# A change to a kernel

A Trainium2 kernel in raw Bass. Each change is traced through the code before it is run; then its result is given, and at the end why.

## The inputs

From the reference program:

~~~python
D_MODEL = 2048
BATCH = 1
SEQ = 512
DEPTH = 2
DEC_BATCH = 8
DEC_SEQ = 8
PAST_LEN = 1024
PAGE_SIZE = 128
N_A_LAYERS = DEPTH // 2
N_B_LAYERS = DEPTH - N_A_LAYERS
D_CONV = D_MODEL
CONV_WIDTH = 3
N_HEADS = 16
Q_LORA_RANK = 512
KV_LORA_RANK = 512
QK_NOPE_DIM = 128
QK_ROPE_DIM = 64
V_HEAD_DIM = 128
D_ATTN = N_HEADS * V_HEAD_DIM
SOFTMAX_SCALE = (QK_NOPE_DIM + QK_ROPE_DIM) ** -0.5
ROPE_THETA = 10000.0
RMS_EPS = 1e-6
Q_BLOCK = 128
kernel_name = "yoco_shortconv_mla_step"
_drawn_inputs = setup_inputs
def setup_inputs(seed: int = 0) -> dict:
    key = jax.random.key(seed)
    ks = jax.random.split(key, 26)
    f32 = jnp.float32
    n_pages = PAST_LEN // PAGE_SIZE
    n_used = DEC_BATCH * n_pages
    n_pool = n_used + max(1, n_used // 4)
    nrm = lambda k, shape, s: jax.random.normal(k, shape, f32) * s
    page_table = jax.random.permutation(ks[0], n_pool)[:n_used].reshape(DEC_BATCH, n_pages).astype(jnp.int32)
    return {
        'x_prompt': nrm(ks[1], (BATCH, SEQ, D_MODEL), 1.0),
        'x_sample': nrm(ks[2], (DEC_BATCH, DEC_SEQ, D_MODEL), 1.0),
        'state_conv': nrm(ks[3], (N_A_LAYERS, DEC_BATCH, CONV_WIDTH - 1, D_CONV), 1.0),
        'cache_ckv': nrm(ks[4], (n_pool, PAGE_SIZE, KV_LORA_RANK), 1.0),
        'cache_kpe': nrm(ks[5], (n_pool, PAGE_SIZE, QK_ROPE_DIM), 1.0),
        'page_table': page_table,
        'c_prompt': nrm(ks[6], (BATCH, D_MODEL), 1.0),
        'c_sample': nrm(ks[7], (DEC_BATCH, D_MODEL), 1.0),
        'w_ada': nrm(ks[8], (DEPTH, D_MODEL, 3 * D_MODEL), 0.5 * D_MODEL ** -0.5),
        'b_ada': nrm(ks[9], (DEPTH, 3 * D_MODEL), 0.02),
        'g_pre': 1.0 + nrm(ks[10], (DEPTH, D_MODEL), 0.02),
        'g_post': 1.0 + nrm(ks[11], (DEPTH, D_MODEL), 0.02),
        'conv_w_in': nrm(ks[12], (N_A_LAYERS, D_MODEL, 4 * D_CONV), D_MODEL ** -0.5),
        'conv_w': nrm(ks[13], (N_A_LAYERS, CONV_WIDTH, D_CONV), CONV_WIDTH ** -0.5),
        'conv_w_out': nrm(ks[14], (N_A_LAYERS, D_CONV, D_MODEL), D_CONV ** -0.5),
        'kv_g_in': 1.0 + nrm(ks[15], (D_MODEL,), 0.02),
        'kv_w_down': nrm(ks[16], (D_MODEL, KV_LORA_RANK + QK_ROPE_DIM), D_MODEL ** -0.5),
        'kv_g_latent': 1.0 + nrm(ks[17], (KV_LORA_RANK,), 0.02),
        'kv_w_up': nrm(ks[18], (KV_LORA_RANK, N_HEADS, QK_NOPE_DIM + V_HEAD_DIM), KV_LORA_RANK ** -0.5),
        'mla_w_in': nrm(ks[19], (N_B_LAYERS, D_MODEL, Q_LORA_RANK + D_ATTN), D_MODEL ** -0.5),
        'mla_g_q': 1.0 + nrm(ks[20], (N_B_LAYERS, Q_LORA_RANK), 0.02),
        'mla_w_uq': nrm(ks[21], (N_B_LAYERS, Q_LORA_RANK, N_HEADS * (QK_NOPE_DIM + QK_ROPE_DIM)), Q_LORA_RANK ** -0.5),
        'mla_w_out': nrm(ks[22], (N_B_LAYERS, D_ATTN, D_MODEL), D_ATTN ** -0.5),
    }
def setup_inputs(seed=0):
    import zlib
    import numpy as np
    out = dict(_drawn_inputs(seed))
    spreads = {}
    factors = {'g_post': 7.071, 'kv_g_in': 2.749, 'kv_g_latent': 2.977, 'mla_g_q': 8.0}
    for name, (base, spread) in spreads.items():
        noise = np.random.default_rng([zlib.crc32(name.encode()), seed]).standard_normal(out[name].shape)
        drawn = base * np.exp(spread * noise) if base else spread * noise
        out[name] = __import__('jax').numpy.asarray(drawn.astype(out[name].dtype))
    for name, factor in factors.items():
        out[name] = (out[name] * factor).astype(out[name].dtype)
    return out
~~~

## The kernel

This version passes the check below. Parts that the changes do not touch are left out, as marked.

~~~python
from contextlib import ExitStack
import numpy as np
import concourse.bass as bass
from concourse import mybir
F32 = mybir.dt.float32
F32R = mybir.dt.float32r
I32 = mybir.dt.int32
ALU = mybir.AluOpType
ACT = mybir.ActivationFunctionType
AX = mybir.AxisListType
P = 128
D = 2048
KT = D // P
TP = 512
NB, NS = 8, 8
TS = NB * NS
T = TP + TS
HALF = T // 2
H = 16
R = 512
CT = R // P
NOPE, ROPE, VD = 128, 64, 128
RH = ROPE // 2
PAST, PAGE = 1024, 128
NPG = PAST // PAGE
POOL_PAGES = 80
BEGUN = 1
SCALE = (NOPE + ROPE) ** -0.5
EPS = 1e-6
NEG = -1e30
G = 4
QT = TP // P
SO_BEGUN = G
CH = 1024
CH3 = 2 * 3 * P
NM = NB + 1
# ... lines 37 to 49 left out
PGT = CT * P + PAGE
PGW = PGT + R
_C = {}
# ... lines 53 to 56 left out
    _C[_name] = (_n, _w)
    _n += _w
SMALL = _n
class Chunk:
# ... lines 61 to 64 left out
    def at(self, d=0):
        return self.c + d if self.i is None else self.i * self.k + (self.c + d)
    @property
    def slot(self):
        return self.c % 2
# ... lines 70 to 76 stand in the diff
        ctx.enter_context(nc.sbuf_tensor("arena", [P, arena_floats], F32))
        top = [0]
        def at(name, off, shape, dt=F32):
            n = int(np.prod(shape[1:]))
            assert off + n <= arena_floats, (name, off + n)
            return nc.alloc_sbuf_tensor_at(name, shape, dt, offset=base + 4 * off)
        def place(n):
            off = top[0]
            top[0] += (n + 7) // 8 * 8
            assert top[0] <= arena_floats, top[0]
            return off
        def sem(name):
            return ctx.enter_context(nc.semaphore(name))
        xo = place(KT * T)
# ... lines 91 to 103 stand in the diff
        ADA_FIRST = at("ada_first_ring", bo + KT * T - 4 * CH, [P, 4, CH])
        WR = at("w_raw", place(2 * CH), [P, 2, CH])
        WH = at("w_hi", place(2 * CH), [P, 2, CH], F32R)
        WL = at("w_lo", place(2 * CH), [P, 2, CH], F32R)
        po = place(2 * KT * T)
        OH = at("operand_hi", po, [P, KT * T], F32R)
# ... lines 110 to 121 stand in the diff
        QS = at("q_batch", po + 11008, [P, CT * P + P])
        WV = at("wv_ring", po, [P, G, CT * VD])
        ao = place(4 * CH)
        ADA_RING = at("ada_ring", ao, [P, 4, CH])
        COS = at("cos", ao, [P, T])
# ... lines 127 to 135 stand in the diff
        MX = at("row_stats", place(24), [P, 24])
        PTB = at("page_ids", place(NB * NPG), [1, NB * NPG], I32)
        ro = place(T)
        R0 = at("rstd0", ro, [P, T])
        uo = place(TP + 8 + NB * (NS + 2))
# ... lines 141 to 155 stand in the diff
            return SM[:, o + lo:o + (w if n is None else lo + n)]
        ident = small("ident")
        def pair(p, rows=P):
            return PS[0:rows, 2 * p:2 * p + 2, 0:HALF]
        def halves(ap):
            return ap.rearrange("p (a n) -> p a n", a=2)
        def toks(ap):
            return ap.rearrange("p (b t) -> p b t", b=NB)
# ... lines 164 to 181 left out
        h1_raw, h1_hi, h1_ready = sem("h1_raw"), sem("h1_hi"), sem("h1_ready")
        ckv_ready, kpe_ready = sem("ckv_ready"), sem("kpe_ready")
# ... lines 184 to 195 stand in the diff
        str_done, spt_v, spt_a, spv_done, ols_ready, olt_done, olt_evac = (
            sem(n) for n in ("str_done", "spt_v", "spt_a", "spv_done", "ols_ready", "olt_done", "olt_evac"))
# ... lines 198 to 204 left out
        dve_step = sem("dve_step")
        stored = sem("stored")
        block = ctx.enter_context(nc.Block())
        @block.sync
        def _(sp):
            def load_w(n, width=CH):
                if n.i is not None or n.c >= 2:
                    sp.wait_ge(w_lo_ready, n.at(-1))
                src = wstream[bass.ds(n.at(), 1), :, 0:width].rearrange("a p n -> p (a n)")
                sp.dma_start(WR[:, n.slot, 0:width], src).then_inc(raw_landed[n.slot], 16)
            def load_ada(blk, j, dst, landed):
                src = adastream[bass.ds(blk, 1), bass.ds(j, 1), :, :].rearrange("a b p n -> p (a b n)")
# ... lines 217 to 253 left out
            sp.dma_start(COS[:, :], cos_in).then_inc(rope_landed, 16)
            sp.dma_start(SIN[:, :], sin_in).then_inc(rope_landed, 16)
            sp.wait_ge(gate_done, KT)
            sp.dma_start(cst_out, CST[:, :]).then_inc(stored, 16)
# ... lines 258 to 260 left out
            for n in range(W_KV + 2, W_MLA + 2):
                load_w(Chunk(n))
                if n == W_MLA:
                    sp.wait_ge(x1_ready, KT)
                    sp.dma_start(x1_park, X[:, :]).then_inc(x_parked, 16)
            with sp.Fori(0, (W_ROPE - W_MLA) // 2) as i:
                for k in range(2):
                    load_w(Chunk(W_MLA + 2 + k, 2, i))
# ... lines 269 to 300 stand in the diff
            with sp.Fori(0, H // G - 1) as g:
                group_loads(g, Chunk(W_GRP + 2, 6, g), False)
            group_loads(H // G - 1, Chunk(W_GRP + 2 + 6 * (H // G - 1)), True)
            sp.wait_ge(qlat_done, H)
# ... lines 305 to 311 stand in the diff
            def load_wv(h, s):
                sp.dma_start(WV[:, s, :], wv_in[bass.ds(h, 1), :, :].rearrange("a p n -> p (a n)")).then_inc(wv_landed[s], 16)
            sp.wait_ge(new_done, NB)
# ... lines 315 to 320 left out
            sp.wait_ge(olt_evac, NB + BEGUN)
            sp.dma_start(X[:, :], x1_park).then_inc(x1_back, 16)
# ... lines 323 to 325 left out
            for kt in range(KT):
                pooled = len([t for t in ON_POOL if t <= kt])
                if kt in ON_POOL:
                    sp.wait_ge(yout_pool, pooled)
# ... lines 330 to 336 stand in the diff
                pool.wait_ge(w_hi_ready, n.at(1))
                pool.tensor_tensor(WL[:, n.slot, 0:width], WR[:, n.slot, 0:width], WH[:, n.slot, 0:width].bitcast(F32),
                                   ALU.subtract).then_inc(w_lo_ready, 1)
# ... lines 340 to 351 left out
            def add(n):
# ... lines 353 to 362 left out
        def _(pe):
# ... lines 364 to 504 left out
            pe.wait_ge(qn_ready, CT)
            for g in range(H // G):
                n = Chunk(W_ROPE + g)
                if g >= 2:
                    pe.wait_ge(rope_evac, g - 1)
                pe.wait_ge(w_hi_ready, n.at(1))
                for w in (WH, WL):
                    if w is WL:
                        pe.wait_ge(w_lo_ready, n.at(1))
                    for k in range(CT):
                        for p in range(2):
                            for a in range(2):
                                for x in (QNH, QNL) if w is WH else (QNH,):
                                    last = pe.matmul(PS[:, 4 * (g % 2) + 2 * p + a, 0:HALF],
                                                     w[:, n.slot, k * 256 + p * P:k * 256 + (p + 1) * P],
                                                     x[:, k * T + a * HALF:k * T + (a + 1) * HALF],
                                                     start=(w is WH and k == 0 and x is QNH),
                                                     stop=(w is WL and k == CT - 1))
# ... lines 523 to 529 stand in the diff
                    pe.wait_ge(w_hi_ready, nn.at(1))
# ... lines 531 to 569 left out
                def sample_queries(j):
                    pe.wait_ge(exp_done, g * 16 + (4 * (G - 1) + j + 1))
# ... lines 572 to 616 stand in the diff
                        s += w
                    last.then_inc(pv_done, 1)
                pe.wait_ge(qlat_evac, g * G + BEGUN)
                query_tiles(n, 0)
# ... lines 621 to 656 stand in the diff
                for j in range(NPG):
                    last = pe.transpose(PS[:, 4 + j // 4, (j % 4) * P:(j % 4 + 1) * P], PRS[:, j * P:(j + 1) * P], ident)
# ... lines 659 to 661 left out
                pe.transpose(PS[0:NS, 6, 0:P], PRS[:, PAST:PAST + NS], ident).then_inc(str_done, 1)
            def sample_values(b, last=False):
# ... lines 664 to 666 left out
                if last:
                    pe.wait_ge(last_landed, 16 * NPG)
                else:
                    pe.wait_ge(nat_landed, b * (16 * NPG) + 16 * NPG)
                for j in range(NPG):
                    pe.matmul(PS[:, 7, :], PTS[:, j * P:(j + 1) * P], (NAT_LAST if last else NAT)[:, j, :], start=(j == 0), stop=False)
                pe.matmul(PS[:, 7, :], PTN[:, :], CKN[:, :], start=False, stop=True).then_inc(spv_done, 1)
# ... lines 674 to 704 left out
        def _(act):
# ... lines 706 to 755 left out
            def project_out(w0, s, ahead):
                def body(i, n, split):
                    for j in range(2):
# ... lines 759 to 765 left out
                        dst = B1[:, bass.ds(i * (2 * T) + j * T, T)]
# ... lines 767 to 809 left out
            with act.Fori(0, CT // 2) as i:
                n = Chunk(W_MLA + 2, 4, i)
                for j in range(2):
                    round_w(n + 2 * j)
                    round_w(n + (2 * j + 1))
                    act.wait_ge(qa_sq_used[j], i + BEGUN)
                    act.activation(halves(TT[j][:, :]), pair(j), ACT.Square).then_inc(qa_sq[j], 1)
                    act.activation(halves(QA[:, bass.ds(i * (2 * T) + j * T, T)]), pair(j), ACT.Copy).then_inc(qa_evac[j], 1)
            def gate_tiles(i, n):
                for j in range(2):
                    round_w(n + 2 * j)
                    round_w(n + (2 * j + 1))
                    dst = B1[:, bass.ds(i * (2 * T) + j * T, T)]
                    act.activation(halves(dst), pair(j), ACT.Silu).then_inc(z1_evac[j], 1)
            gate_tiles(0, Chunk(W_MLA + 2 * CT + 2))
            root(5)
            for k in range(CT):
                act.wait_ge(qn_raw, k + 1)
                act.activation(QNH[:, k * T:(k + 1) * T], QA[:, k * T:(k + 1) * T], ACT.Copy).then_inc(qn_hi, 1)
            with act.Fori(1, H // 2) as i:
                gate_tiles(i, Chunk(W_MLA + 2 * CT + 2, 4, i))
# ... lines 831 to 872 stand in the diff
                if not first:
                    act.wait_ge(str_done, b * 3)
                act.activation(PRS[:, 0:6 * P].rearrange("p (a n) -> p a n", a=2), PS[:, 0:2, 0:3 * P], ACT.Exp,
                               bias=MX[:, 4:5], scale=SCALE, accum_out=MX[:, 8:9])
                act.activation(PRS[:, 6 * P:PAST], PS[:, 2, 0:2 * P], ACT.Exp, bias=MX[:, 4:5], scale=SCALE,
                               accum_out=MX[:, 9:10])
                act.activation(PRS[:, PAST:PAST + NS], MX[:, 16:24], ACT.Exp, bias=MX[:, 4:5], scale=SCALE,
                               accum_out=MX[:, 10:11]).then_inc(s_exp, 1)
            def sample_probs(b):
                act.wait_ge(str_done, b * 3 + 2)
                act.activation(PTS[:, 4 * P:8 * P], PS[:, 5, :], ACT.Copy).then_inc(spt_a, 1)
            def sample_out(b):
                act.wait_ge(s_norm, b + 1)
                act.wait_ge(spv_done, b + 1)
                act.activation(OLS[:, :], PS[:, 7, :], ACT.Copy, scale=MX[:, 12:13]).then_inc(ols_ready, 1)
# ... lines 888 to 899 left out
        def _(dve):
            steps = [0, None]
            def step(ins):
                ins.then_inc(dve_step, 1)
                steps[0] += 1
                if steps[1] is None:
                    dve.wait_ge(dve_step, steps[0])
                else:
                    i, per, first = steps[1]
                    dve.wait_ge(dve_step, (i - first) * per + steps[0] if first else i * per + steps[0])
            def copy(out, in_):
                return dve.tensor_scalar(out, in_, 1.0, None, ALU.mult)
            def loop(first, end, per, body):
                before = steps[0]
                with dve.Fori(first, end) as i:
                    steps[1] = (i, per, first)
                    body(i)
                    assert steps[0] == before + per, (steps[0] - before, per)
                    steps[1] = None
                steps[0] = before + per * (end - first)
# ... lines 920 to 980 left out
            def conv(m):
# ... lines 982 to 985 left out
                so = _C["state"][0]
# ... lines 987 to 1031 left out
            def residual(r, which, s, before, ready, end=None):
                for j in range(2):
                    dve.wait_ge(s["scaled"][j], KT // 2)
                def add(n):
# ... lines 1036 to 1083 left out
            dve.tensor_tensor(halves(KPE[0:ROPE, :]), pair(2, ROPE), halves(R0[0:ROPE, :]), ALU.mult).then_inc(kv_evac, 1)
# ... lines 1085 to 1090 left out
            for t in range(CT):
                c = CKV[:, t * T:(t + 1) * T]
                dve.scalar_tensor_tensor(out=c, in0=c, scalar=small("glat", t, 1), in1=R1[:, :],
                                         op0=ALU.mult, op1=ALU.mult).then_inc(ckv_ready, 1)
            step(dve.tensor_tensor(ACC[0:RH, :], KPE[RH:ROPE, :], SIN[RH:ROPE, :], ALU.mult))
            step(dve.tensor_tensor(ACC[RH:ROPE, :], KPE[0:RH, :], SIN[0:RH, :], ALU.mult))
# ... lines 1097 to 1103 stand in the diff
                    dve.wait_ge(qa_sq[j], i + 1)
                    dve.tensor_tensor(ACC[:, :], ACC[:, :], TT[j][:, :], ALU.add).then_inc(qa_sq_used[j], 1)
                    dve.wait_ge(qa_sq_used[j], i + 1 + BEGUN)
            loop(0, CT // 2, 0, qa_squares)
            rstd(5, R)
            for j in range(2):
                dve.wait_ge(qa_evac[j], CT // 2 + BEGUN)
            for k in range(CT):
                c = QA[:, k * T:(k + 1) * T]
                dve.scalar_tensor_tensor(out=c, in0=c, scalar=small("gq", k, 1), in1=R0[:, :],
                                         op0=ALU.mult, op1=ALU.mult).then_inc(qn_raw, 1)
            for k in range(CT):
                c = slice(k * T, (k + 1) * T)
                dve.wait_ge(qn_hi, k + 1)
                dve.tensor_tensor(QNL[:, c], QA[:, c], QNH[:, c].bitcast(F32), ALU.subtract).then_inc(qn_ready, 1)
            for k in range(CT):
# ... lines 1120 to 1140 stand in the diff
                        dve.wait_ge(score_done, g * 16 + (4 * j + i + 1))
                        if j:
# ... lines 1143 to 1192 stand in the diff
                dve.tensor_reduce(MX[:, 0:1], PS[:, 0:2, 0:3 * P], AX.XY, ALU.max)
                dve.tensor_reduce(MX[:, 1:2], PS[:, 2, 0:2 * P], AX.X, ALU.max)
                step(dve.tensor_reduce(MX[:, 2:3], MX[:, 16:24], AX.X, ALU.max))
                step(dve.tensor_reduce(MX[:, 3:4], MX[:, 0:3], AX.X, ALU.max))
                dve.tensor_scalar(MX[:, 4:5], MX[:, 3:4], -SCALE, None, ALU.mult).then_inc(s_bias, 1)
            def sample_new(b, first):
# ... lines 1199 to 1201 left out
                dve.tensor_copy(CKN[:, :], PS[0:NS, 3, :]).then_inc(new_evac, 1)
            def sample_probs(b, first):
# ... lines 1204 to 1207 left out
                dve.reciprocal(MX[:, 12:13], MX[:, 11:12]).then_inc(s_norm, 1)
# ... lines 1209 to 1243 left out
def kernel(x_prompt, x_sample, state_conv, cache_ckv, cache_kpe, page_table, c_prompt, c_sample,
# ... lines 1245 to 1295 left out
        np.eye(P, dtype=np.float32), np.ones((P, P), np.float32), sel, mask, mask8], axis=1)
# ... lines 1297 to 1304 left out
    pages = np.concatenate([ct, kp, cache_ckv], axis=2)
# ... lines 1306 to 1311 left out
    args = {k: nc.dram_tensor(k, v.shape, mybir.dt.from_np(v.dtype), kind="ExternalInput").ap() for k, v in ins.items()}
# ... lines 1313 to 1318 stand in the diff
    def rows(a):
# ... lines 1320 to 1326 left out
~~~

## The check

Each version is built for the chip and then run in the instruction-level simulator with its race detector on. The run must end, and the outputs must be finite and agree with the reference within bounds. A version can fail by a data race, a semaphore race, a deadlock, NaN or inf, wrong values, a read of memory that it has not written, or a refusal by the build. The simulator fills memory that was never written with NaN and refuses most reads of bytes that still belong to an earlier tile. The race detector takes semaphore waits and drains, with what follows from them, as order. Queue order serves between TensorE's matmuls and transposes, except in the row-tile case below; on another engine it does not order a compute instruction's write after an earlier compute instruction's read, whatever the distance. It also counts as data races, when nothing orders them, two engines on one PSUM bank and 32-partition quadrant, reads included; two matmuls from different row tiles of one tiling mode into one bank and quadrant; and two Pool instructions in which different Q7 cores both read or both write the same 16 partitions, the cores being counted from each operand's start partition. A wait on an engine's compute instruction covers its earlier compute instructions. Most reads of SBUF or PSUM bytes last written under another tensor's name are refused, padding included.

## Change 1, to the kernel above

~~~diff
--- before.py
+++ after.py
@@ -70,7 +70,7 @@
     def turns(self):
         return self.c // 2 + 1 if self.i is None else self.i * (self.k // 2) + (self.c // 2 + 1)
 def build(nc, wstream, adastream, x_in, small_in, cos_in, sin_in, pages, ptab, wk_in, wv_in,
-          y_out, cst_out, ckv_out, kpe_out, x1_park):
+          y_out, cst_out, ckv_out, kpe_out, x1_park, rope_park):
     with ExitStack() as ctx:
         base = 16512
         arena_floats = 53200
@@ -91,13 +91,14 @@
         X = at("x_residual", xo, [P, KT * T])
         QA = at("q_latent", xo, [P, CT * T])
         PT = at("probs_t", xo, [P, 10 * P])
-        QPE = at("q_rope_group", xo + 1280, [P, 2 * TP])
-        KTT = at("k_nope_t", xo + 2304, [P, G * TP])
+        KHH = at("k_rope_hi", xo + 1280, [P, TP], F32R)
+        KL0 = at("k_rope_lo", xo + 1792, [P, TP], F32R)
+        KTH = at("k_nope_hi", xo + 2304, [P, G * TP], F32R)
+        CKVS = at("latent_sample", xo + 4352, [P, CT, TS])
         QNH = at("q_latent_hi", xo + 4608, [P, CT * T], F32R)
         QNL = at("q_latent_lo", xo + 6912, [P, CT * T], F32R)
-        OLS = at("sample_out_latent", xo, [P, R])
-        CKN = at("new_latent", xo + 512, [NS, R])
-        NAT_LAST = at("page_latent_last", xo + 1024, [P, NPG, R])
+        NAT_LAST = at("page_latent_last", xo, [P, NPG, R])
+        PGB = at("page_t_end", xo + 4608, [P, 3, PGT])
         bo = place(KT * T)
         B1 = at("tiles", bo, [P, KT * T])
         HX = at("h_ring", bo, [P, 4 * T])
@@ -110,12 +111,15 @@
         OL = at("operand_lo", po + KT * T, [P, KT * T], F32R)
         CKH = at("latent_hi", po, [P, CT * TP], F32R)
         CKL = at("latent_lo", po + 2048, [P, CT * TP], F32R)
-        QPA = at("q_rope_all", po + 4096, [P, (H // 2) * TP])
-        QN = at("q_nope", po + 8192, [P, G, T])
+        QPE = at("q_rope_split", po + 4096, [P, G * TP], F32R)
+        KTL = at("k_nope_lo", po + 6144, [P, G * TP], F32R)
+        QNHI = at("q_nope_hi", po + 8192, [P, G, T], F32R)
         V = at("values", po + 10496, [P, QT, G * VD])
         QLAT = at("q_lat", po + 12544, [P, CT, NB, P])
         QPS = at("q_rope_sample", po + 16640, [ROPE, NB, H, NS])
-        PG = at("page_t", po, [P, NPG + 1, PGT])
+        PGA = at("page_t", po, [P, 6, PGT])
+        OLS = at("sample_out_latent", po + 3840, [P, R])
+        CKN = at("new_latent", po + 4352, [NS, R])
         NAT = at("page_latent", po + 5760, [P, NPG, R])
         PTS = at("probs_t_sample", po + 9856, [P, NPG * P])
         PTN = at("probs_t_new", po + 10880, [NS, P])
@@ -127,9 +131,13 @@
         SIN = at("sin", ao + T, [P, T])
         WK = [at("wk0", ao, [P, CT * P]), at("wk1", ao + CT * P, [P, CT * P]), at("wk2", po + 17664, [P, CT * P])]
         CKV = at("latent", ao + 2 * T, [P, CT * T])
+        QNLO = at("q_nope_lo", ao + 2 * T, [P, G, T], F32R)
         KPE = at("k_rope", ao + 2 * T + CT * T, [P, T])
-        MOD = at("mod", place(96 * NM), [P, 96, NM])
-        SM = at("small", place(SMALL), [P, SMALL])
+        mo = place(96 * NM)
+        MOD = at("mod", mo, [P, 96, NM])
+        so = place(SMALL)
+        SM = at("small", so, [P, SMALL])
+        QNS = at("q_nope_sample", so + _C["c"][0], [P, G, P])
         AT = at("mod_scale", place(KT * NM), [P, KT, NM])
         CST = at("conv_state", place(KT * 18), [P, KT * 18])
         PART = at("ada_part", place(AB), [P, AB])
@@ -141,15 +149,19 @@
         UP = at("u_prompt", uo, [P, TP + 2])
         US = at("u_sample", uo + TP + 8, [P, NB, NS + 2])
         R1 = at("rstd1", uo, [P, T])
-        WK.append(at("wk3", ro, [P, CT * P]))
+        WK.append(at("wk3", mo, [P, CT * P]))
         to = place(3 * T)
         T1 = at("tmp1", to, [P, T])
         T2 = at("tmp2", to + T, [P, T])
         ACC = at("acc", to + 2 * T, [P, T])
-        PR = at("probs", to, [P, 10 * P])
+        PROBS = [at(f"probs{i}", ro + 10 * P * i, [P, 10 * P]) for i in range(2)]
         PRS = at("probs_sample", to, [P, PAST + NS])
         RS = [R0, R1]
         TT = [T1, T2]
+        QB = [at(f"rope_b{i}", po + 12544 + i * T, [P, T]) for i in range(4)]
+        ROT = [(T1, T2, ACC, R1), tuple(QB)]
+        offs = [(to, to + T, to + 2 * T, uo), tuple(po + 12544 + i * T for i in range(4))]
+        RSP = [[at(f"rope_split{s}{i}", o, [P, TP], F32R) for i, o in enumerate(offs[s])] for s in range(2)]
         PS = ctx.enter_context(nc.psum_tensor("ps", [P, 8, 512], F32))
         def small(name, lo=0, n=None):
             o, w = _C[name]
@@ -184,12 +196,17 @@
         qa_sq, qa_sq_used, qa_evac = ([sem(f"{k}{i}") for i in range(2)] for k in ("qa_sq", "qa_sq_used", "qa_evac"))
         z1_evac = [sem(f"z1_evac{i}") for i in range(2)]
         qn_raw, qn_hi, qn_ready = sem("qn_raw"), sem("qn_hi"), sem("qn_ready")
-        rope_evac, qr_ready, ck_hi, ck_ready = sem("rope_evac"), sem("qr_ready"), sem("ck_hi"), sem("ck_ready")
+        rope_evac, ck_hi, ck_ready = sem("rope_evac"), sem("ck_hi"), sem("ck_ready")
+        rope_turned, rope_hi, rope_lo = sem("rope_turned"), sem("rope_hi"), sem("rope_lo")
+        rope_parked = [sem(f"rope_parked{i}") for i in range(2)]
+        qpe_landed, kpe_hi, kpe_split = sem("qpe_landed"), sem("kpe_hi"), sem("kpe_split")
+        ckvs_ready, ckv_stored = sem("ckvs_ready"), sem("ckv_stored")
+        q_hi, q_lo, k_hi, k_lo = sem("q_hi"), sem("q_lo"), sem("k_hi"), sem("k_lo")
         wk_landed = [sem(f"wk_landed{i}") for i in range(G)]
-        k_evac, v_evac, q_evac, qpe_ready = sem("k_evac"), sem("v_evac"), sem("q_evac"), sem("qpe_ready")
+        v_evac = sem("v_evac")
         qlat_done, qlat_evac = sem("qlat_done"), sem("qlat_evac")
         score_done, bias_ready, exp_done, p_ready = sem("score_done"), sem("bias_ready"), sem("exp_done"), sem("p_ready")
-        tr_done, ptv_evac, pta_evac, pv_done, o_done = (sem(n) for n in ("tr_done", "ptv_evac", "pta_evac", "pv_done", "o_done"))
+        tr_done, pt_evac, pv_done, o_done = (sem(n) for n in ("tr_done", "pt_evac", "pv_done", "o_done"))
         pgt_landed, nat_landed, last_landed = sem("pgt_landed"), sem("nat_landed"), sem("last_landed")
         sq_ready, sqk_done, new_done, new_evac = sem("sq_ready"), sem("sqk_done"), sem("new_done"), sem("new_evac")
         s_bias, s_exp, s_norm = sem("s_bias"), sem("s_exp"), sem("s_norm")
@@ -269,32 +286,50 @@
             for n in range(W_ROPE + 2, W_GRP + 2):
                 load_w(Chunk(n))
             sp.wait_ge(ckv_ready, CT)
-            sp.dma_start(ckv_out, CKV[:, :]).then_inc(stored, 16)
+            sp.dma_start(ckv_out, CKV[:, :]).then_inc(ckv_stored, 16)
             sp.wait_ge(kpe_ready, 1)
             sp.dma_start(kpe_out, KPE[0:ROPE, :]).then_inc(stored, 16)
             def load_wk(h, s):
                 sp.dma_start(WK[s][:, :], wk_in[bass.ds(h, 1), :, :].rearrange("a p n -> p (a n)")).then_inc(wk_landed[s], 16)
+            def park_rope(g):
+                sp.wait_ge(rope_lo, g + 1)
+                for kind, t in enumerate((1, 3, 0, 2)):
+                    sp.dma_start(rope_park[kind, g, :, :], RSP[g % 2][t][:, :].bitcast(F32)).then_inc(rope_parked[g % 2], 16)
+            def load_rope(g, turns, s):
+                sp.wait_ge(rope_parked[s], 64 * turns)
+                for kind in range(4):
+                    src = rope_park[kind, bass.ds(g, 1), :, :].rearrange("a (j r) n -> r (a j) n", j=G)
+                    sp.dma_start(QPE[RH * kind:RH * kind + RH, :].bitcast(F32).rearrange("p (j n) -> p j n", j=G), src).then_inc(qpe_landed, 16)
+            for g in range(2):
+                park_rope(g)
+            load_rope(0, 1, 0)
+            for g in range(2, H // G):
+                park_rope(g)
             sp.wait_ge(rope_evac, H // G)
             for j in range(G):
                 load_wk(j, j)
             def load_pages(b, dst, lo, hi, landed, used, per=0):
                 for j in range(NPG):
+                    page = dst(j)
                     pid = sp.value_load(PTB[0:1, bass.ds(b * NPG + j, 1)], min_val=0, max_val=POOL_PAGES - 1)
                     if j % 3 == 0 and used is not None and (j == 0 or per):
                         sp.wait_ge(used[0], used[1] + j // 3 * per)
-                    sp.dma_start(dst[:, j, :], pages[bass.ds(pid, 1), :, lo:hi].rearrange("a p n -> p (a n)")).then_inc(landed, 16)
+                    sp.dma_start(page, pages[bass.ds(pid, 1), :, lo:hi].rearrange("a p n -> p (a n)")).then_inc(landed, 16)
             def load_keys(b, used=None):
-                load_pages(b, PG, 0, PGT, pgt_landed, used, 1)
+                load_pages(b, lambda j: PGA[:, j, :] if j < 6 else PGB[:, j - 6, :], 0, PGT, pgt_landed, used, 1)
             def load_latents(b, used=None):
-                load_pages(b, NAT, PGT, PGW, nat_landed, used)
+                load_pages(b, lambda j: NAT[:, j, :], PGT, PGW, nat_landed, used)
             def group_loads(g, n, last):
                 for k in range(6):
                     load_w(n + k)
                 if last:
                     sp.wait_ge(ptab_landed, 16)
                     sp.wait_ge(w_used, W_OUT)
-                    sp.wait_ge(qpe_ready, H // G)
                     load_keys(0)
+                else:
+                    sp.wait_ge(score_done, g * 16 + 16)
+                    sp.wait_ge(rope_parked[1], 128)
+                    load_rope(g + 1, 2, 0)
                 for j in range(0 if last else G):
                     sp.wait_ge(qlat_done, g * G + (j + 1))
                     load_wk(g * G + (j + G), j)
@@ -305,7 +340,7 @@
             load_latents(0)
             load_keys(1, (sqk_done, 1))
             sp.wait_ge(pv_done, H + BEGUN)
-            load_pages(NB - 1, NAT_LAST, PGT, PGW, last_landed, None)
+            load_pages(NB - 1, lambda j: NAT_LAST[:, j, :], PGT, PGW, last_landed, None)
             with sp.Fori(1, NB - 1) as b:
                 load_keys(b + 1, (sqk_done, b * 3 + 1))
                 load_latents(b, (spv_done, b))
@@ -330,7 +365,8 @@
                 else:
                     sp.wait_ge(yout_ready, kt + 1 - pooled)
                 sp.dma_start(y_out[:, kt * T:(kt + 1) * T], X[:, kt * T:(kt + 1) * T]).then_inc(stored, 16)
-            sp.wait_ge(stored, 16 * (3 + KT))
+            sp.wait_ge(ckv_stored, 16)
+            sp.wait_ge(stored, 16 * (2 + KT))
         @block.gpsimd
         def _(pool):
             def rest(n, width=CH):
@@ -523,7 +559,7 @@
                 last.then_inc(w_used, 1)
             pe.wait_ge(rope_evac, H // G - 1)
             pe.wait_ge(ck_ready, CT)
-            pe.wait_ge(kpe_ready, 1)
+            pe.wait_ge(kpe_split, 1)
             with pe.Fori(0, H // G) as g:
                 n = Chunk(W_GRP, 6, g)
                 def key_tiles(nn, c):
@@ -572,45 +608,44 @@
                     pe.wait_ge(wk_landed[j], g * 16 + 16)
                     for k in range(CT):
                         last = pe.matmul(PS[:, j, k * P:(k + 1) * P], WK[j][:, k * P:(k + 1) * P],
-                                         QN[:, j, T - P:T], start=True, stop=True)
+                                         QNS[:, j, :], start=True, stop=True)
                     last.then_inc(qlat_done, 1)
                 def scores(j):
-                    r = ROPE * (j % 2)
+                    if j == 0:
+                        pe.wait_ge(qpe_landed, g * 64 + 64)
                     for i in range(QT):
                         if j == 0:
-                            pe.wait_ge(k_evac, g * G + (i + 1))
+                            pe.wait_ge(k_lo, g * G + (i + 1))
                         else:
                             pe.wait_ge(exp_done, g * 16 + (4 * (j - 1) + i + 1))
                         nk = (i + 1) * P
-                        pe.matmul(PS[:, i, 0:nk], QN[:, j, i * P:(i + 1) * P], KTT[:, j * TP:j * TP + nk],
-                                  start=True, stop=False)
-                        q0 = (j // 2) * TP + i * P
-                        pe.matmul(PS[:, i, 0:nk], QPE[r:r + ROPE, q0:q0 + P], KPE[r:r + ROPE, 0:nk],
-                                  start=False, stop=True).then_inc(score_done, 1)
+                        out, q, k = PS[:, i, 0:nk], slice(i * P, (i + 1) * P), slice(j * TP, j * TP + nk)
+                        pe.matmul(out, QNHI[:, j, q], KTH[:, k], start=True, stop=False)
+                        pe.matmul(out, QNLO[:, j, q], KTH[:, k], start=False, stop=False)
+                        pe.matmul(out, QNHI[:, j, q], KTL[:, k], start=False, stop=False)
+                        qr = QPE[:, j * TP + i * P:j * TP + (i + 1) * P]
+                        pe.matmul(out, qr, KHH[:, 0:nk], start=False, stop=False)
+                        pe.matmul(out, qr, KL0[:, 0:nk], start=False, stop=True).then_inc(score_done, 1)
                 def turn_probs(j):
                     pe.wait_ge(p_ready, g * G + (j + 1))
                     if j == 0:
                         pe.wait_ge(v_evac, g * G + G)
                     else:
-                        pe.wait_ge(ptv_evac, g * 8 + 2 * j)
-                        pe.wait_ge(pta_evac, g * G + j)
+                        pe.wait_ge(pt_evac, g * 12 + 3 * j)
                     s = 0
                     for k in range(QT):
                         for i in range(k, QT):
                             o = P * (i * (i + 1) // 2 + k)
-                            last = pe.transpose(PS[:, 4 + s // 4, (s % 4) * P:(s % 4 + 1) * P], PR[:, o:o + P], ident)
+                            last = pe.transpose(PS[:, 4 + s // 4, (s % 4) * P:(s % 4 + 1) * P], PROBS[j % 2][:, o:o + P], ident)
                             s += 1
                             if s in (4, 8, 10):
                                 last.then_inc(tr_done, 1)
                 def values(j):
-                    pe.wait_ge(ptv_evac, g * 8 + (2 * j + 1))
                     pe.wait_ge(o_done, g * G + (j + BEGUN))
                     s = 0
                     for k in range(QT):
-                        if k == 1:
-                            pe.wait_ge(pta_evac, g * G + (j + 1))
-                        if k == 2:
-                            pe.wait_ge(ptv_evac, g * 8 + (2 * j + 2))
+                        if k < 3:
+                            pe.wait_ge(pt_evac, g * 12 + (3 * j + k + 1))
                         w = QT - k
                         last = pe.matmul(PS[:, 7, k * P:TP], V[:, k, j * VD:(j + 1) * VD], PT[:, s * P:(s + w) * P],
                                          start=(k == 0), stop=(k == QT - 1))
@@ -621,36 +656,43 @@
                 pe.wait_ge(rope_evac, H // G)
                 pe.wait_ge(o_done, g * G + BEGUN)
                 query_tiles(n + 1, 1)
-                pe.wait_ge(q_evac, g * G + 2)
+                pe.wait_ge(q_lo, g * G + 2)
                 key_tiles(n + 2, 0)
                 key_tiles(n + 3, 1)
-                pe.wait_ge(qpe_ready, g + 1)
                 scores(0)
-                pe.wait_ge(q_evac, g * G + 4)
+                pe.wait_ge(q_lo, g * G + 4)
                 value_tiles(n + 4, 0)
                 value_tiles(n + 5, 1)
-                for j in range(1, G):
-                    scores(j)
-                    turn_probs(j - 1)
-                    values(j - 1)
-                for j in range(G):
-                    sample_queries(j)
-                turn_probs(G - 1)
-                values(G - 1)
+                scores(1)
+                turn_probs(0)
+                scores(2)
+                values(0)
+                turn_probs(1)
+                scores(3)
+                values(1)
+                turn_probs(2)
+                sample_queries(0)
+                sample_queries(1)
+                values(2)
+                turn_probs(3)
+                sample_queries(2)
+                sample_queries(3)
+                values(3)
             def sample_scores(b, first):
                 pe.wait_ge(sq_ready, b + 1)
                 pe.wait_ge(pgt_landed, b * (16 * NPG) + 16 * NPG)
                 for c in range(3):
+                    pg = PGB if c == 2 else PGA[:, 3 * c:3 * c + 3, :]
                     for k in range(CT):
                         pe.matmul(PS[:, c, 0:3 * P].rearrange("p (a n) -> p a n", a=3), QS[:, k * P:(k + 1) * P],
-                                  PG[:, 3 * c:3 * c + 3, k * P:(k + 1) * P], start=(k == 0), stop=False)
-                    last = pe.matmul(PS[:, c, 0:3 * P].rearrange("p (a n) -> p a n", a=3), QS[0:ROPE, CT * P:],
-                                     PG[0:ROPE, 3 * c:3 * c + 3, CT * P:], start=False, stop=True)
+                                  pg[:, 0:3, k * P:(k + 1) * P], start=(k == 0), stop=False)
+                    last = pe.matmul(PS[:, c, 0:3 * P].rearrange("p (a n) -> p a n", a=3), QS[:, CT * P:],
+                                     pg[:, 0:3, CT * P:], start=False, stop=True)
                     last.then_inc(sqk_done, 1)
                 if not first:
                     pe.wait_ge(olt_evac, b + (BEGUN - 1))
                 for k in range(CT):
-                    last = pe.transpose(PS[0:NS, 3, k * P:(k + 1) * P], PG[:, NPG, k * P:k * P + NS], ident)
+                    last = pe.transpose(PS[0:NS, 3, k * P:(k + 1) * P], PGB[:, 2, k * P:k * P + NS], ident)
                 last.then_inc(new_done, 1)
             def sample_turn(b):
                 pe.wait_ge(s_exp, b + 1)
@@ -831,42 +873,52 @@
             act.wait_ge(ckv_ready, CT)
             for k in range(CT):
                 act.activation(CKH[:, k * TP:(k + 1) * TP], CKV[:, k * T:k * T + TP], ACT.Copy).then_inc(ck_hi, 1)
+            act.wait_ge(qn_ready, CT)
+            act.wait_ge(kpe_ready, 1)
+            for r in range(2):
+                act.activation(KHH[r * ROPE:(r + 1) * ROPE, :], KPE[0:ROPE, 0:TP], ACT.Copy).then_inc(kpe_hi, 1)
             for g in range(H // G):
                 round_w(Chunk(W_ROPE + 2 + g))
+                act.wait_ge(rope_turned, g + 1)
+                for t in (0, 2):
+                    act.activation(RSP[g % 2][t + 1][:, :], ROT[g % 2][t][:, 0:TP], ACT.Copy, scale=SCALE).then_inc(rope_hi, 1)
             with act.Fori(0, H // G) as g:
                 n = Chunk(W_GRP + 2, 6, g)
-                act.wait_ge(pv_done, g * G + BEGUN)
+                act.wait_ge(ckv_stored, 16)
                 for c in range(2):
                     round_w(n + c)
                     for jj in range(2):
-                        act.activation(halves(QN[:, 2 * c + jj, :]), pair(2 * c + jj), ACT.Copy).then_inc(q_evac, 1)
-                act.wait_ge(qn_ready, CT)
-                act.wait_ge(qr_ready, H // G)
-                act.activation(QPE[:, :], QPA[:, bass.ds(g * (2 * TP), 2 * TP)], ACT.Copy).then_inc(qpe_ready, 1)
+                        h = 2 * c + jj
+                        act.activation(halves(QNHI[:, h, :]), pair(h), ACT.Copy, scale=SCALE)
+                        act.activation(QNS[:, h, :], PS[:, 2 * h + 1, HALF - P:HALF], ACT.Copy).then_inc(q_hi, 1)
                 for c in range(2):
                     round_w(n + (2 + c))
                     for jj in range(2):
                         j = 2 * c + jj
-                        act.activation(KTT[:, j * TP:(j + 1) * TP], PS[:, j, :], ACT.Copy).then_inc(k_evac, 1)
+                        act.activation(KTH[:, j * TP:(j + 1) * TP], PS[:, j, :], ACT.Copy).then_inc(k_hi, 1)
                 def exps(j):
-                    if j:
-                        act.wait_ge(tr_done, g * 12 + 3 * j)
+                    if j >= 2:
+                        act.wait_ge(tr_done, g * 12 + 3 * (j - 1))
                     for i in range(QT):
                         o, w = P * (i * (i + 1) // 2), (i + 1) * P
                         act.wait_ge(bias_ready, g * 16 + (4 * j + i + 1))
-                        act.activation(PR[:, o:o + w], PS[:, i, 0:w], ACT.Exp, bias=MX[:, 4 + i:5 + i],
-                                       scale=SCALE, accum_out=MX[:, 8 + i:9 + i]).then_inc(exp_done, 1)
+                        act.activation(PROBS[j % 2][:, o:o + w], PS[:, i, 0:w], ACT.Exp, bias=MX[:, 4 + i:5 + i],
+                                       scale=1.0, accum_out=MX[:, 8 + i:9 + i]).then_inc(exp_done, 1)
                 def evac(j):
-                    act.wait_ge(tr_done, g * 12 + (3 * j + 2))
-                    act.activation(PT[:, 4 * P:8 * P], PS[:, 5, :], ACT.Copy).then_inc(pta_evac, 1)
+                    for c in range(3):
+                        w = 4 * P if c < 2 else 2 * P
+                        act.wait_ge(tr_done, g * 12 + (3 * j + c + 1))
+                        act.activation(PT[:, 4 * c * P:4 * c * P + w], PS[:, 4 + c, 0:w], ACT.Copy).then_inc(pt_evac, 1)
+                for s in range(2):
+                    act.wait_ge(rope_parked[s], 128)
                 exps(0)
                 for c in range(2):
                     round_w(n + (4 + c))
                 for t in range(QT):
                     act.activation(V[:, t, :], PS[:, 4 + t, :], ACT.Copy).then_inc(v_evac, 1)
                 for j in range(1, G):
+                    exps(j)
                     evac(j - 1)
-                    exps(j)
                 evac(G - 1)
             def sample_exps(b, first):
                 act.wait_ge(s_bias, b + 1)
@@ -1097,7 +1149,8 @@
             step(dve.tensor_tensor(KPE[0:ROPE, :], KPE[0:ROPE, :], COS[0:ROPE, :], ALU.mult))
             step(dve.tensor_tensor(KPE[0:RH, :], KPE[0:RH, :], ACC[0:RH, :], ALU.subtract))
             step(dve.tensor_tensor(KPE[RH:ROPE, :], KPE[RH:ROPE, :], ACC[RH:ROPE, :], ALU.add))
-            dve.tensor_copy(KPE[ROPE:P, 0:TP], KPE[0:ROPE, 0:TP]).then_inc(kpe_ready, 1)
+            dve.wait_ge(dve_step, steps[0])
+            dve.sem_inc(kpe_ready, 1)
             step(dve.memset(ACC[:, :], 0.0))
             def qa_squares(i):
                 for j in range(2):
@@ -1120,21 +1173,32 @@
                 dve.wait_ge(ck_hi, k + 1)
                 dve.tensor_tensor(CKL[:, k * TP:(k + 1) * TP], CKV[:, k * T:k * T + TP],
                                   CKH[:, k * TP:(k + 1) * TP].bitcast(F32), ALU.subtract).then_inc(ck_ready, 1)
+            copy(CKVS[:, :, :], CKV[:, :].rearrange("p (k n) -> p k n", k=CT)[:, :, TP:T]).then_inc(ckvs_ready, 1)
+            dve.wait_ge(qn_ready, CT)
+            dve.memset(KL0[ROPE:P, :].bitcast(F32), 0.0)
+            dve.wait_ge(kpe_hi, 2)
+            dve.tensor_tensor(KL0[0:ROPE, :], KPE[0:ROPE, 0:TP], KHH[0:ROPE, :].bitcast(F32), ALU.subtract).then_inc(kpe_split, 1)
             for g in range(H // G):
                 dve.wait_ge(w_used, W_ROPE + g + 1)
-                for dst, p, tab in ((T1, 0, COS), (T2, 1, SIN), (ACC, 1, COS)):
+                a1, a2, b1, b2 = ROT[g % 2]
+                if g >= 2:
+                    dve.wait_ge(rope_parked[g % 2], 64)
+                for dst, p, tab in ((a1, 0, COS), (a2, 1, SIN), (b1, 1, COS)):
                     dve.tensor_tensor(halves(dst[:, :]), pair(2 * (g % 2) + p), halves(tab[:, :]), ALU.mult)
-                dve.tensor_tensor(halves(R1[:, :]), pair(2 * (g % 2)), halves(SIN[:, :]), ALU.mult).then_inc(rope_evac, 1)
+                dve.tensor_tensor(halves(b2[:, :]), pair(2 * (g % 2)), halves(SIN[:, :]), ALU.mult).then_inc(rope_evac, 1)
                 dve.wait_ge(rope_evac, g + 1)
+                dve.tensor_tensor(a1[:, :], a1[:, :], a2[:, :], ALU.subtract)
+                dve.tensor_tensor(b1[:, :], b1[:, :], b2[:, :], ALU.add).then_inc(rope_turned, 1)
+                dve.wait_ge(rope_turned, g + 1)
                 for j in range(G):
                     s = slice(RH * j, RH * j + RH)
-                    r, c = ROPE * (j % 2), (2 * g + j // 2) * TP
-                    dve.tensor_tensor(QPA[r:r + RH, c:c + TP], T1[s, 0:TP], T2[s, 0:TP], ALU.subtract)
-                    dve.tensor_tensor(QPA[r + RH:r + ROPE, c:c + TP], ACC[s, 0:TP], R1[s, 0:TP], ALU.add)
-                    dve.tensor_tensor(QPS[0:RH, :, G * g + j, :], toks(T1[s, TP:T]), toks(T2[s, TP:T]), ALU.subtract)
-                    last = dve.tensor_tensor(QPS[RH:ROPE, :, G * g + j, :], toks(ACC[s, TP:T]), toks(R1[s, TP:T]), ALU.add)
-                last.then_inc(qr_ready, 1)
-                dve.wait_ge(qr_ready, g + 1)
+                    copy(QPS[0:RH, :, G * g + j, :], toks(a1[s, TP:T]))
+                    copy(QPS[RH:ROPE, :, G * g + j, :], toks(b1[s, TP:T]))
+                dve.wait_ge(rope_hi, 2 * g + 2)
+                for t in (0, 2):
+                    last = dve.scalar_tensor_tensor(out=RSP[g % 2][t][:, :], in0=ROT[g % 2][t][:, 0:TP], scalar=SCALE,
+                                                    in1=RSP[g % 2][t + 1][:, :].bitcast(F32), op0=ALU.mult, op1=ALU.subtract)
+                last.then_inc(rope_lo, 1)
             def group(g):
                 def maxima(j):
                     for i in range(QT):
@@ -1143,50 +1207,56 @@
                             dve.wait_ge(exp_done, g * 16 + (4 * (j - 1) + i + 1))
                         d = PS[:, i, i * P:(i + 1) * P]
                         step(dve.tensor_tensor(d, d, small("mask"), ALU.add))
-                        step(dve.tensor_reduce(MX[:, i:i + 1], PS[:, i, 0:(i + 1) * P], AX.X, ALU.max))
-                        dve.tensor_scalar(MX[:, 4 + i:5 + i], MX[:, i:i + 1], -SCALE, None, ALU.mult).then_inc(bias_ready, 1)
+                        dve.tensor_reduce(MX[:, 4 + i:5 + i], PS[:, i, 0:(i + 1) * P], AX.X, ALU.max, negate=True).then_inc(bias_ready, 1)
                 def normalise(j):
+                    dve.wait_ge(exp_done, g * 16 + (4 * j + 4))
+                    step(dve.reciprocal(MX[:, 12:16], MX[:, 8:12]))
                     for i in range(QT):
                         o, w = P * (i * (i + 1) // 2), (i + 1) * P
-                        dve.wait_ge(exp_done, g * 16 + (4 * j + i + 1))
-                        step(dve.reciprocal(MX[:, 12 + i:13 + i], MX[:, 8 + i:9 + i]))
-                        last = dve.tensor_scalar(PR[:, o:o + w], PR[:, o:o + w], MX[:, 12 + i:13 + i], None, ALU.mult)
+                        pr = PROBS[j % 2][:, o:o + w]
+                        last = dve.tensor_scalar(pr, pr, MX[:, 12 + i:13 + i], None, ALU.mult)
                     last.then_inc(p_ready, 1)
-                def turned(j):
-                    dve.wait_ge(tr_done, g * 12 + (3 * j + 1))
-                    dve.tensor_copy(PT[:, 0:4 * P], PS[:, 4, :]).then_inc(ptv_evac, 1)
-                    dve.wait_ge(tr_done, g * 12 + (3 * j + 3))
-                    dve.tensor_copy(PT[:, 8 * P:10 * P], PS[:, 6, 0:2 * P]).then_inc(ptv_evac, 1)
                 def out(j):
                     dve.wait_ge(pv_done, g * G + (j + 1 + BEGUN))
                     o = B1[:, bass.ds(g * (G * T) + j * T, TP)]
                     dve.tensor_tensor(o, PS[:, 7, :], o, ALU.mult).then_inc(o_done, 1)
-                maxima(0)
-                normalise(0)
-                for j in range(1, G):
-                    maxima(j)
-                    turned(j - 1)
-                    normalise(j)
-                    out(j - 1)
-                for j in range(G):
+                def sample_query(j):
                     dve.wait_ge(qlat_done, g * G + (j + 1))
                     dst = QLAT[:, :, :, bass.ds(g * (G * NS) + j * NS, NS)]
                     src = PS[:, j, :].rearrange("p (k n) -> p k n", k=CT)[:, :, TS:P]
                     copy(dst, src.rearrange("p k (b t) -> p k b t", b=NB)).then_inc(qlat_evac, 1)
-                turned(G - 1)
-                out(G - 1)
+                for h in range(G):
+                    dve.wait_ge(q_hi, g * G + (h + 1))
+                    dve.scalar_tensor_tensor(out=halves(QNLO[:, h, :]), in0=pair(h), scalar=SCALE,
+                                             in1=halves(QNHI[:, h, :].bitcast(F32)), op0=ALU.mult, op1=ALU.subtract).then_inc(q_lo, 1)
+                for h in range(G):
+                    dve.wait_ge(k_hi, g * G + (h + 1))
+                    dve.tensor_tensor(KTL[:, h * TP:(h + 1) * TP], PS[:, h, :], KTH[:, h * TP:(h + 1) * TP].bitcast(F32),
+                                      ALU.subtract).then_inc(k_lo, 1)
+                for j in range(G):
+                    maxima(j)
+                    normalise(j)
+                    if j >= 2:
+                        out(j - 2)
+                sample_query(0)
+                sample_query(1)
+                out(2)
+                sample_query(2)
+                sample_query(3)
+                out(3)
             for j in range(2):
                 dve.wait_ge(z1_evac[j], H // 2 + BEGUN)
-            loop(0, H // G, G * QT * 3, group)
-            step(dve.memset(PG[:, NPG, :], 0.0))
+            loop(0, H // G, G * (QT + 1), group)
+            step(dve.memset(PGB[:, 2, :], 0.0))
+            step(dve.memset(QS[ROPE:P, CT * P:], 0.0))
             def sample_prepare(b, first):
                 if not first:
                     dve.wait_ge(new_done, b)
                 copy(QS[:, 0:CT * P].rearrange("p (k n) -> p k n", k=CT), QLAT[:, :, bass.ds(b, 1), :].rearrange("p k a n -> p k (a n)"))
                 copy(QS[0:ROPE, CT * P:], QPS[:, bass.ds(b, 1), :, :].rearrange("p a h t -> p (a h t)"))
-                copy(PG[0:ROPE, NPG, CT * P:CT * P + NS], KPE[0:ROPE, bass.ds(b * NS + TP, NS)])
-                copy(PG[:, NPG, 0:CT * P].rearrange("p (k n) -> p k n", k=CT)[:, :, 0:NS],
-                     CKV[:, :].rearrange("p (k n) -> p k n", k=CT)[:, :, bass.ds(b * NS + TP, NS)]).then_inc(sq_ready, 1)
+                copy(PGB[0:ROPE, 2, CT * P:CT * P + NS], KPE[0:ROPE, bass.ds(b * NS + TP, NS)])
+                copy(PGB[:, 2, 0:CT * P].rearrange("p (k n) -> p k n", k=CT)[:, :, 0:NS],
+                     CKVS[:, :, bass.ds(b * NS, NS)]).then_inc(sq_ready, 1)
             def sample_maxima(b):
                 dve.wait_ge(sqk_done, b * 3 + 3)
                 step(dve.tensor_tensor(MX[:, 16:24], PS[:, 2, 2 * P:2 * P + NS], small("mask8"), ALU.add))
@@ -1313,6 +1383,7 @@
     outs = {"y_out": (P, KT * T), "cst_out": (P, KT * 18), "ckv_out": (P, CT * T), "kpe_out": (ROPE, T)}
     for k, s in outs.items():
         args[k] = nc.dram_tensor(k, s, F32, kind="ExternalOutput").ap()
+    args["rope_park"] = nc.dram_tensor("rope_park", (4, H // G, P, TP), F32, kind="Internal").ap()
     args["x1_park"] = nc.dram_tensor("x1_park", (P, KT * T), F32, kind="Internal").ap()
     build(nc, **args)
     r = run_bass_kernel_spmd(nc, [ins], core_ids=[0]).results[0]
~~~

### Trace

1. The hunks in order.
 - build gains `rope_park`.
 - The X region gets KHH 1280..1792, KL0 1792..2304, KTH 2304..4352, CKVS 4352..4608, NAT_LAST 0..4096 and PGB 4608..6528.
 - The po region gets PGA 0..3840, OLS 3840..4352, CKN 4352..4864, QPE 4096..6144, KTL 6144..8192 and QNHI 8192..10496.
 - QNLO lies over CKV, QNS over the "c" constants, and wk3 over MOD.
 - PROBS is doubled from `ro`; the rope rotation alternates between T1/T2/ACC/R1 and QB over QLAT.
 - New semaphores cover hi/lo splits, parking and `pt_evac`; `ckv_stored` is split off.
 - SP parks and reloads rope; pages go through `dst(j)`.
 - PE scores become five F32R matmuls, the turn/values order changes, and sample scores use 128 rows.
 - ACT takes all PT evacuations; its `pv_done` wait goes.
 - DVE gets the rotation, the lo parts, a negated maximum and a new step count.
 - A DRAM tensor is added.

2. Space. No `place` grew: `mo` and `so` only name existing ones. PROBS needs 2560 floats from ro; 576 + 600 + 1728 = 2904 are placed there. QB ends at po+12544+2304 = 14848, before QPS at 16640. QNLO is 2304 floats, exactly CKV, so KPE stays intact.

3. Are KHH and KL0 written while QA is still read? They lie in QA's 0..2304. ACT has `act.wait_ge(qn_ready, CT)`, and DVE waits for the same before its memset. The last QA reads are the QNL subtractions that raise `qn_ready`. PE waits `kpe_split`, which follows `kpe_hi` 2 and the memset.

4. `kpe_ready` is now raised by `dve.sem_inc`, a sequencer-side increment, which is no completion signal by itself under the Trainium skill's PSUM page. Just before it stands `dve.wait_ge(dve_step, steps[0])`, so the KPE writes have completed.

5. Rope rotation by hand.
 - g=0 writes T1, T2, ACC, R1 and waits `rope_evac` 1. It forms a1 and b1, then waits `rope_turned` 1.
 - ACT writes the hi parts over a2 and b2 (`rope_hi` 2) while DVE reads only a1 and b1. DVE waits 2g+2 = 2, then writes the lo parts in place elementwise.
 - g=1 uses QB. g=2 waits `rope_parked[0]` 64, which only park 0's four DMAs can have supplied, because park 2 needs `rope_lo` 3. g=3 is the same with slot 1.
 - Old OL bytes under QB: `w_used` W_ROPE+2 is a PE completion after the projections that read OL.

6. Could SP deadlock there? Its last load before parking is chunk W_GRP+1 = W_ROPE+5, needing chunk W_ROPE+3 rounded, at ACT g=1. Reaching that needs only `rope_turned` 1, and no park. Then park 0 and 1, `load_rope(0,1,0)`, park 2 and 3 run. No cycle.

7. Rope values. Kinds 0 to 3 are t = 1, 3, 0, 2: hi a, hi b, lo a, lo b, at partitions 0, 32, 64, 96. KHH repeats k-hi in both halves and KL0 has zeros above 64. The products give hi·khi + lo·khi + hi·klo. The source view is [32, 4, 512] and the destination the same. The DMA views F32R as F32, so HWDGE does no cast.

8. Does a QPE reload overwrite data in use? The load for g+1 waits `score_done` g*16+16 and both parks at 128. PE waits `qpe_landed` 64, 128, 192, 256; each set of four is issued after the previous group's scores, so counts cannot mix. SP has issued all six weight loads by then, and scores(3) needs nothing from SP beyond those.

9. The removed ACT wait `pv_done` protected the query buffers and V. ACT now writes QNHI after round_w, whose body is not printed. The passing evacuation of `pair` needed completion of that chunk's matmuls, and those follow values(3) of the earlier group on PE, where matmuls complete in order. QNLO, V and PT reads are covered likewise.

10. CKV beneath QNLO: ACT waits `ckv_stored` 16 before `q_hi`, and DVE waits `q_hi` before QNLO. DVE's own CKVS copy is covered by its later wait on `rope_evac`. CKH reads are covered by `ck_hi`. CKVS at 4352..4608 is outside NAT_LAST and PGB and is read under its own name.

11. PSUM banks. Key tiles reuse banks 0-3 after `q_lo` 4g+2, where both engines have read pairs 0 and 1. Value tiles wait `q_lo` 4g+4. DVE reads each query or key bank only after ACT's `q_hi` or `k_hi`. Scores wait `k_lo` i+1 per bank. No two engines meet.

12. Single PT: can evac(j) overwrite what values(j-1) reads? PE order is turn 0, scores 2, values 0, turn 1, scores 3, values 1, turn 2, values 2, turn 3, values 3. Each turn follows the earlier values, so evac's `tr_done` wait orders it. Transposes into banks 4-6 wait `pt_evac` 12g+3j for j above 0, and `v_evac` g*G+G for j = 0. In values, k=2 uses s=7 and 8, needing chunk 2, and waits 3j+3.

13. PROBS: exps(2) waits `tr_done` 12g+3, exps(3) 12g+6; each covers the transposes two heads back. Before exps(0), ACT waits both `rope_parked` at 128, protecting the parked tiles beneath. QLAT over QB is written only after these exps.

14. Progress of one group. DVE does maxima/normalise 0, 1, 2, out(0), then 3, out(1). PE values(1) needs out(0), which follows exps(2), which needs only turn 0. Values(2) needs out(1), after exps(3), needing turn 1. Samples 0 and 1 precede values(2) and match DVE's order; out(2) precedes values(3). No cycle.

15. Counts: 16 maxima steps plus 4 reciprocals = 20 = G*(QT+1). MX[8:12] is read in a waited step before the next bias. MX[4+i] is rewritten after `exp_done`. `stored` now has cst, kpe and KT outputs: 2+KT.

16. Scaling: QNHI/QNLO and the parked rope carry SCALE and the exponent uses 1.0. QNS and QPS stay unscaled for the sample exponent with SCALE. QNS takes columns 160..288 of bank 2h+1, which is T-P..T.

17. Sample phase. PGA follows `w_used` W_OUT, after CKH/CKL and QNH reads. NAT 5760..9856 follows `qlat_done` H, after scores(3), and stops short of V. NAT_LAST follows the last `pv_done`. The upper QS rows and PGB slot 2 are memset first; the host's kp rows are left out but occupy all 128 partitions. QS over V follows out(3).

18. Left out: which constants follow "c" within 512 floats, and the MOD indices read after wk3. With 48 columns per layer, wk3 covers columns below 57, and a third-part gate of layer 1 would be at 80 and above. The builder's acceptance of `negate=True`, `sem_inc` and F32-viewed writes to F32R is not shown either.

19. No printed line gives a fault. The riskiest new access is ACT's write of the single PT, closed by PE order and `tr_done`; the QNS and wk3 overlays remain the main uncertainty. The forecast is a pass.

Verdict before the run: it passes the check (chance of passing: 77 in 100).

### Result

The version passed the check. It also gave the right result on a Trainium2 chip.

## Why change 1 passed

A near version failed with a data race:

~~~text
RaceCondition: Single-core race (core 0)
WRITE(k_rope_hi_52) without proper synchronization with prior op READ(q_latent_50) which is DVE instruction #629, but this WRITE is only synchronized with DVE instructions through #626.
Prior Instruction I-7568 : DVE TensorTensor wait:S[qn_hi]>=3 out=[dt.float32r@q_latent_lo_57_set+1152:[[2304, 128], [1, 576]]] in=[dt.float32@q_latent_50_set+1152:[[2304, 128], [1, 576]], dt.float32@q_latent_hi_56_set+1152:[[2304, 128], [1, 576]]] op=AluOpType.subtract  update:S[qn_ready]++1
[cut]
~~~

From that version to this one:

~~~diff
--- before.py
+++ after.py
@@ -874,4 +874,5 @@
             for k in range(CT):
                 act.activation(CKH[:, k * TP:(k + 1) * TP], CKV[:, k * T:k * T + TP], ACT.Copy).then_inc(ck_hi, 1)
+            act.wait_ge(qn_ready, CT)
             act.wait_ge(kpe_ready, 1)
             for r in range(2):
@@ -1174,4 +1175,5 @@
                                   CKH[:, k * TP:(k + 1) * TP].bitcast(F32), ALU.subtract).then_inc(ck_ready, 1)
             copy(CKVS[:, :, :], CKV[:, :].rearrange("p (k n) -> p k n", k=CT)[:, :, TP:T]).then_inc(ckvs_ready, 1)
+            dve.wait_ge(qn_ready, CT)
             dve.memset(KL0[ROPE:P, :].bitcast(F32), 0.0)
             dve.wait_ge(kpe_hi, 2)
~~~

The easiest break is the new placement of `KHH` (1280 to 1792) and `KL0` (1792 to 2304) inside the bytes of `QA` (0 to 2304). DVE reads `QA` in the four `QNL` subtractions, and without a wait on `qn_ready` nothing here orders the key split after them. The last of them is the last read of `QA`, and each raises `qn_ready`.

ACT has `act.wait_ge(qn_ready, CT)` before it writes `KHH`, and DVE has `dve.wait_ge(qn_ready, CT)` before `dve.memset(KL0[ROPE:P, :].bitcast(F32), 0.0)`.

The near version lacks both waits. ACT then has `ckv_ready`, `kpe_ready` and its earlier `qn_raw` waits, all raised before the subtractions. The message names exactly this: WRITE of `k_rope_hi` against the READ of `q_latent` at offset 1152, width 576. That is the k = 2 subtraction, and it shares 1280 to 1728 with `KHH`. ACT was ordered only through #626, likely the last `qn_raw` product, three before #629.

The message does not name the DVE wait. By the check's rule, queue order on DVE does not order a write after an earlier read. The `KL0` memset covers 1792 to 2304, inside the k = 3 read of 1728 to 2304, so that wait closes a second hazard of the same kind. No run removed it alone.

The deciding rule comes from the check and the message: reused bytes need a wait or an explicit drain covering the old readers before a compute instruction writes them.

The trace in hindsight. The forecast was right. Step 3 decided it: it found `KHH` and `KL0` inside `QA`, named the QNL subtractions as the last readers and quoted the `qn_ready` wait; the near version's message confirms that hazard.

The recounts hold: 2904 floats from `ro`, 20 DVE steps per group, `tr_done` 12g+3 and 12g+6, columns 160 to 288.

Step 9 rested on the unprinted `round_w`. Step 17 took the filling of the upper `kp` rows from lines left out. Step 18 left open the constants after "c", the `MOD` indices, `negate=True`, `sem_inc` and the F32-viewed writes. The pass settles the builder's acceptance and the overlays in the simulator, and the separate chip run gave the right result.

To carry over. When a buffer is re-placed over one that is being retired, list the last readers of the old bytes and check that every engine writing the new name, the reader's own engine included, is ordered after them by a wait or an explicit drain: a wait on a semaphore raised by those readers or by a later compute instruction of their engine serves, one raised by the old buffer's producers alone does not.
